# A change to a kernel

A Trainium2 kernel in Tile. Each change is traced through the code before it is run; then its result is given, and at the end why.

## The inputs

From the reference program:

~~~python
D_MODEL = 1024
BATCH = 1
SEQ = 512
DEPTH = 2
GRID_W = 64
CTX_LEN = 256
N_RET_HEADS = 4
RET_HEAD_DIM = 128
N_GLA_HEADS = 4
GLA_KEY_DIM = 64
GLA_VAL_DIM = 128
GLA_GATE_RANK = 16
GLA_GATE_NORM = 16.0
D_FF = 4 * D_MODEL
CHUNK = 64
ROPE_BASE = 10000.0
LN2 = 0.6931471805599453
EPS = 1e-6
RET_W = N_RET_HEADS * RET_HEAD_DIM
GLA_K = N_GLA_HEADS * GLA_KEY_DIM
GLA_V = N_GLA_HEADS * GLA_VAL_DIM
MIX_W = RET_W + GLA_V
IN_SPLITS = (RET_W, RET_W, RET_W, RET_W, GLA_K, GLA_K, GLA_V, GLA_V, GLA_GATE_RANK, GLA_GATE_RANK)
IN_W = 4 * RET_W + 2 * GLA_K + 2 * GLA_V + 2 * GLA_GATE_RANK
kernel_name = 'hybrid_retention_gla_dit_block'
_drawn_inputs = setup_inputs
def setup_inputs(seed: int = 0) -> dict:
    key = jax.random.key(seed)
    ks = jax.random.split(key, 17)
    f32 = jnp.float32
    def nrm(k, shape, s):
        return jax.random.normal(k, shape, f32) * s
    heads = jnp.arange(N_RET_HEADS, dtype=f32)
    base = jnp.stack([-(5.0 + heads) * LN2, -(5.5 + heads) * LN2], axis=0)
    ret_decay = base[None] + nrm(ks[8], (DEPTH, 2, N_RET_HEADS), 0.01)
    return {
        'x': nrm(ks[0], (BATCH, SEQ, D_MODEL), 1.0),
        'c': nrm(ks[1], (BATCH, D_MODEL), 1.0),
        'ctx': nrm(ks[2], (BATCH, CTX_LEN, D_MODEL), 1.0),
        'c_ctx': nrm(ks[3], (D_MODEL,), 1.0),
        'ada_w': nrm(ks[4], (DEPTH, D_MODEL, 6 * D_MODEL), 0.5 * D_MODEL ** -0.5),
        'ada_b': nrm(ks[5], (DEPTH, 6 * D_MODEL), 0.02),
        'norm1_g': 1.0 + nrm(ks[6], (DEPTH, D_MODEL), 0.02),
        'w_in': nrm(ks[7], (DEPTH, D_MODEL, IN_W), D_MODEL ** -0.5),
        'ret_decay': ret_decay,
        'gla_gate_up': nrm(ks[9], (DEPTH, 2, GLA_GATE_RANK, GLA_K), GLA_GATE_RANK ** -0.5),
        'gla_gate_b': nrm(ks[10], (DEPTH, 2, GLA_K), 0.1),
        'gla_norm_g': 1.0 + nrm(ks[11], (DEPTH, GLA_VAL_DIM), 0.02),
        'w_out': nrm(ks[12], (DEPTH, MIX_W, D_MODEL), MIX_W ** -0.5),
        'norm2_g': 1.0 + nrm(ks[13], (DEPTH, D_MODEL), 0.02),
        'w_mlp1': nrm(ks[14], (DEPTH, D_MODEL, D_FF), D_MODEL ** -0.5),
        'w_mlp2': nrm(ks[15], (DEPTH, D_FF, D_MODEL), D_FF ** -0.5),
        'final_g': 1.0 + nrm(ks[16], (D_MODEL,), 0.02),
    }
def setup_inputs(seed=0):
    import zlib
    import numpy as np
    out = dict(_drawn_inputs(seed))
    spreads = {}
    factors = {'norm1_g': 5.214,
     'gla_gate_b': 6.107,
     'gla_norm_g': 8.0,
     'norm2_g': 4.362,
     'final_g': 2.843}
    for name, (base, spread) in spreads.items():
        noise = np.random.default_rng([zlib.crc32(name.encode()), seed]).standard_normal(out[name].shape)
        drawn = base * np.exp(spread * noise) if base else spread * noise
        out[name] = jnp.asarray(drawn.astype(out[name].dtype))
    for name, factor in factors.items():
        out[name] = (out[name] * factor).astype(out[name].dtype)
    return out
~~~

## The kernel

This version passes the check below. Parts that the changes do not touch are left out, as marked.

~~~python
from contextlib import ExitStack
import numpy as np
import concourse.bass as bass
import concourse.tile as tile
from concourse import mybir
from concourse._compat import with_exitstack
F32 = mybir.dt.float32
F32R = mybir.dt.float32r
U8 = mybir.dt.uint8
AF = mybir.ActivationFunctionType
ALU = mybir.AluOpType
AX = mybir.AxisListType
P = 128
D = 1024
KK = D // P
LAT, CTX = 512, 256
T = LAT + CTX
NCH = T // P
DEPTH = 2
NH = 4
FF = 4096
EPS = 1e-6
GATE_NORM = 16.0
RET_SCALE = 128 ** -0.5
GLA_SCALE = 64 ** -0.5
UFF = 512
UT = UFF // P
NU = FF // UFF
WCOL = 1024
NSLOT = 36
NSPL = 6
NRAW = 4
AHEAD = 4
class Item:
    def __init__(self, name, fn, slabs=(), deps=(), ahead=AHEAD):
        self.name, self.fn, self.slabs, self.deps, self.ahead = name, fn, list(slabs), list(deps), ahead
class Chains:
    WIDTH = 3
    def __init__(self):
        self.live, self.queued, self.todo = [], [], []
    def start(self, gen):
        self.live.append(Chain(gen))
        self.live[-1].step()
        return self.live[-1]
    def queue(self, gen):
        self.todo.append(Chain(gen))
        return self.todo[-1]
    def tick(self):
        for c in self.live + self.queued:
            c.step()
        self.live = [c for c in self.live if not c.done]
        self.queued = [c for c in self.queued if not c.done]
        if self.todo and len(self.queued) < self.WIDTH:
            self.queued.append(self.todo.pop(0))
            self.queued[-1].step()
    def flush(self):
        while self.todo or self.queued:
            self.tick()
    def finish(self, chain):
        while not chain.done:
            self.tick()
# ... lines 62 to 70 left out
class Act:
    def __init__(self, hi, lo):
        self.hi, self.lo, self.made = hi, lo, []
# ... lines 74 to 77 left out
SCHEDULE = """
vg0 g0A g2A g1A
vg1 g0B g1B g2B
vg2 g1C g2C g0C
vr0 g0qk g1qk
vr1 g0S g0K g1S
vr2 g0D g1K tabs
gq1 g1D g0O g3A
gk1 g1O g0N g3B
g2qk qa0 g1N g3C
qb0 g2S g2K g3qk
ka0 g3S g3K g2D
kb0 g3D g2O
qa1 g3O g2N r11
qb1 r12 g3N
ka1 r13 r01
kb1 r1N r02
g5 r03 r31
g1 r32 r0N y5
g6 r33 y1 r21
g0 r22 y6 r3N
g3 r23 y0
# ... lines 100 to 105 stand in the diff
def build(ctx: ExitStack, tc, a):
    nc = tc.nc
    nc.scalar.preload_act_table_set("natural_log_exp_and_others")
    ctx.enter_context(tc.manual_schedule())
    const = ctx.enter_context(tc.tile_pool(name="const", bufs=1))
    wraw = ctx.enter_context(tc.tile_pool(name="wraw", bufs=NRAW))
    wspl = ctx.enter_context(tc.tile_pool(name="wspl", bufs=NSPL))
    tp = ctx.enter_context(tc.tile_pool(name="tab", bufs=1))
    mp = ctx.enter_context(tc.tile_pool(name="mp", bufs=NSLOT))
    tmp_pool = ctx.enter_context(tc.tile_pool(name="tmp", bufs=6))
    sp = ctx.enter_context(tc.tile_pool(name="small", bufs=2))
    dram = ctx.enter_context(tc.tile_pool(name="dram", bufs=1, space=bass.MemoryType.DRAM))
    ps = ctx.enter_context(tc.tile_pool(name="ps", bufs=7, space=bass.MemoryType.PSUM))
    psa = ctx.enter_context(tc.tile_pool(name="psa", bufs=1, space=bass.MemoryType.PSUM))
    ch = Chains()
    def bank(name):
        return ps.tile([P, 512], F32, tag="ps", name=name)
    def work(name, dt=F32):
        return mp.tile([P, T], dt, tag="m", name=name)
# ... lines 125 to 134 left out
    ALLG = [(0, LAT), (LAT, T)]
# ... lines 136 to 152 left out
    xs = [work(f"x_{kk}") for kk in range(KK)]
    def load_x(t0, t1):
        for kk in range(KK):
# ... lines 156 to 159 left out
    nc.vector.memset(ones_d, 1.0 / D)
# ... lines 161 to 177 left out
    class Slab:
        def __init__(self, src, name, engine=nc.vector):
            self.src, self.name, self.engine = src, name, engine
        def load(self):
            self.raw = wraw.tile([P, WCOL], F32, tag="raw", name=f"raw_{self.name}")
            nc.sync.dma_start(self.raw, self.src)
        def split(self):
            self.hi = wspl.tile([P, WCOL], F32R, tag="hi", name=f"hi_{self.name}")
            self.lo = wspl.tile([P, WCOL], F32R, tag="lo", name=f"lo_{self.name}")
            nc.scalar.copy(self.hi, self.raw)
            self.engine.tensor_sub(self.lo, self.raw, f32(self.hi))
    class RankSlab(Slab):
        def split(self):
            self.hi = wspl.tile([P, WCOL], F32R, tag="hi", name=f"hi_{self.name}")
            nc.scalar.copy(self.hi, self.raw)
            c = [t.rearrange("p (k m) -> p k m", m=P)[:, :, 32:64] for t in (self.hi, self.raw, f32(self.hi))]
            nc.vector.tensor_sub(*c)
    mod = [const.tile([P, 2, 48], F32, name=f"mod{l}") for l in range(DEPTH)]
    def ada_finish(l, pt, tiles, n, fold=1):
# ... lines 197 to 201 left out
        tt = bank(f"adat_{l}_{tiles[0]}")
# ... lines 203 to 205 left out
        src = tt.rearrange("p (j c m) -> p j c m", j=4, c=4)
        for i in range(fold * len(tiles)):
            f = tiles[i % len(tiles)]
            dst = mod[l][:, :, f : f + n // P]
            nc.vector.tensor_tensor(
                dst, src[:, 0 : n // P, i, 0:2].rearrange("p j v -> p v j"),
                dst if i >= len(tiles) else rep(adab[:, l, f : f + n // P], 2), op=ALU.add,
            )
    def ada_step(state, l, g, kk):
        if kk == 0:
            state["pt"] = psa.tile([P, 512], F32, tag="psa", name=f"ada_{l}_{g}")
        pt = state["pt"]
        w = state.pop("w", None)
        if w is None:
# ... lines 220 to 225 left out
        if kk == KK - 1:
            state["end", l, g] = ch.start(ada_finish(l, pt, [16 * g + 4 * c for c in range(4)], 512))
    def ada_load(l, g, kk):
        ws = []
        for i in range(2):
            w = wraw.tile([P, WCOL], F32, tag="raw", name=f"adaw_{l}_{g}_{kk}_{i}")
            c0 = g * 2048 + i * WCOL
            nc.sync.dma_start(w, a["ada_w"][l, kk * P : (kk + 1) * P, c0 : c0 + WCOL])
            ws.append(w)
        return ws
# ... lines 236 to 239 left out
    def ada_next():
        if ada_queue:
            l, g, kk = ada_queue.pop(0)
# ... lines 243 to 245 left out
    def ada_drain(l, g):
        while any(q[:2] == (l, g) for q in ada_queue):
            ada_next()
        ch.finish(ada_state["end", l, g])
# ... lines 250 to 253 left out
    def ada_sums(l):
        acc = tp.tile([P, 2, WCOL], F32, tag="rtab", name=f"adaacc_{l}")
        todo = [(u, kk) for u in range(6) for kk in range(KK)]
        def load(i):
            u, kk = todo[i]
            w = wraw.tile([P, WCOL], F32, tag="raw", name=f"adaw_{l}_{u}_{kk}")
            nc.sync.dma_start(w, a["ada_w"][l, kk * P : (kk + 1) * P, u * WCOL : (u + 1) * WCOL])
            return w
        nxt = load(0)
        for i, (u, kk) in enumerate(todo):
            w, nxt = nxt, load(i + 1) if i + 1 < len(todo) else None
            for v in range(2):
                c = cs[:, kk, v : v + 1]
                if kk == 0:
                    nc.vector.tensor_scalar(acc[:, v], w, c, None, op0=ALU.mult)
                else:
                    nc.vector.scalar_tensor_tensor(acc[:, v], w, c, acc[:, v], op0=ALU.mult, op1=ALU.add)
            yield
            if kk == KK - 1:
                pt = psa.tile([P, 512], F32, tag="psa", name=f"ada_{l}_{u}")
                for v in range(2):
                    for c in range(4):
                        nc.tensor.matmul(
                            pt[32 * c : 32 * c + 32, 0:256], onehot[:, v], acc[:, v, 256 * c : 256 * c + 256],
                            start=(v == 0), stop=(v == 1),
                        )
                ada_state["end", l] = ch.start(ada_finish(l, pt, [8 * u + 2 * c for c in range(4)], 256))
                yield
    QF = 256
    quarter_w = {}
# ... lines 284 to 290 stand in the diff
                    work(f"adaw0_{q}_{i}_{k}")[:, 0 : 2 * QF].rearrange("p (s f) -> p s f", s=2) for k in range(2)
                ]
            for k in range(2):
                kk = 2 * i + k
                src = a["ada_w"][0, kk * P : (kk + 1) * P, 0:2048].rearrange("p (s q f) -> p s q f", s=2, f=QF)
                nc.sync.dma_start(ws[k], src[:, :, q])
                quarter_w[q, kk] = ws[k]
    def quarter(q, middle=None, end=None):
        pt = psa.tile([P, 512], F32, tag="psa", name=f"ada0_{q}")
        for k2 in range(KK // 2):
            if k2 == 2 and middle:
                middle()
            for c in range(4):
                kk = 2 * k2 + c // 2
                nc.tensor.matmul(
                    pt[32 * c : 32 * c + 32, 0:QF], cs[:, kk, :], quarter_w[q, kk][:, c % 2],
                    start=(k2 == 0), stop=(k2 == KK // 2 - 1),
                )
# ... lines 309 to 317 stand in the diff
    quarter_load(2)
    quarter_load(3)
    def run(plan):
        order, last = [], {}
        for i, it in enumerate(plan):
            for s in it.slabs:
                if s not in last:
                    order.append(s)
                last[s] = i
        loaded = ready = 0
        def advance(i, upto):
            nonlocal loaded, ready
            upto = min(upto, len(order))
            while ready < upto:
                if ready >= NSPL and last[order[ready - NSPL]] >= i:
                    break
                while loaded < min(ready + NRAW - 2, len(order)):
                    order[loaded].load()
                    loaded += 1
                order[ready].split()
                ready += 1
        need = 0
        for i, it in enumerate(plan):
            for s in it.slabs:
                need = max(need, order.index(s) + 1)
            advance(i, need + it.ahead)
            assert ready >= need, it.name
            it.fn()
            ch.tick()
            if it.slabs:
                advance(i + 1, need + AHEAD)
# ... lines 349 to 361 stand in the diff
            xh, xl = acts[k].hi[:, t0:t1], acts[k].lo[:, t0:t1]
            w = slice(c0 + k * P, c0 + k * P + P)
            if isinstance(slab, RankSlab):
# ... lines 365 to 371 stand in the diff
            self.name, self.ssum, self.out, self.sums, self.late = name, None, [None] * KK, [], []
        def square(self, kk, t0, t1, first):
            if self.ssum is None:
                self.ssum = work(f"ssum_{self.name}")
            x, ssum = xs[kk][:, t0:t1], self.ssum[:, t0:t1]
            if first:
                nc.scalar.activation(ssum, x, AF.Square)
                return
            sq = temp(f"sq_{self.name}_{kk}_{t0}")[:, 0 : t1 - t0]
            nc.scalar.activation(sq, x, AF.Square)
            yield
            nc.vector.tensor_add(ssum, ssum, sq)
        def add_square(self, *args):
            self.sums.append(ch.start(self.square(*args)))
        def late_square(self, kk, t0, t1):
            sq = temp(f"sq_{self.name}_{kk}_{t0}")[:, 0 : t1 - t0]
            nc.scalar.activation(sq, xs[kk][:, t0:t1], AF.Square)
            self.late.append(sq)
        def stat(self, t0, t1):
            for c in self.sums:
                ch.finish(c)
            pt = bank(f"st_{self.name}_{t0}")
# ... lines 394 to 407 left out
        def apply(self, kk, l, shift, v, t0, t1):
            hh, hl = self.out[kk].hi[:, t0:t1], self.out[kk].lo[:, t0:t1]
# ... lines 410 to 417 left out
        def apply_all(self, l, shift, v, t0, t1, ks=range(KK)):
            for kk in ks:
                if self.out[kk] is None:
                    self.out[kk] = Act(
                        work(f"hh_{self.name}_{kk}", F32R), work(f"hl_{self.name}_{kk}", F32R)
                    )
            for kk in ks:
                c = ch.queue(self.apply(kk, l, shift, v, t0, t1))
                self.out[kk].made.append((t0, t1, c))
# ... lines 427 to 429 left out
            op0=ALU.mult, op1=ALU.add,
        )
    norm0 = Norm("n1_0")
    def squares(t0, t1, late=KK):
        for kk in range(KK):
            if kk < late:
                norm0.add_square(kk, t0, t1, kk == 0)
            else:
                norm0.late_square(kk, t0, t1)
            if kk:
                ch.tick()
    def fill(n):
        pt = bank(f"fill{n}")
        for _ in range(n):
            nc.tensor.matmul(pt[:, 0:P], ones_d, ones_d, start=True, stop=True)
    def quarter_norm(q, groups):
        for t0, t1 in groups:
            norm0.apply_all(0, 0, int(t0 > 0), t0, t1, (2 * q, 2 * q + 1))
# ... lines 448 to 461 stand in the diff
        quarter_end(0, end)
        fill(20)
        sl0[0].split()
# ... lines 465 to 472 stand in the diff
        end = quarter(1)
        quarter_norm(0, ALLG[1:])
        quarter_end(1, end)
        quarter_norm(1, ALLG)
        start_project(0, ALLG[1:])
        quarter_step(2)
        quarter_finish(2)
    def quarter_step(q):
        quarter_chain[q] = quarter(q)
        start_project(q - 1, ALLG)
    def quarter_finish(q):
        quarter_end(q, quarter_chain[q])
        quarter_norm(q, ALLG)
        for _ in range(6):
            ch.tick()
    late = {}
    def load_late():
        for name, shape in (("delta", [P, P]), ("ramp", [P, 2, P]), ("cosT", [P, LAT]), ("sinT", [P, LAT])):
            late[name] = load_const(name, shape)
    nrd = DEPTH * 2 * NH
    seg = const.tile([P, T], U8, name="seg")
    maskb = const.tile([P, NCH, P], U8, name="maskb")
    lgam = const.tile([P, nrd], F32, name="lgam")
    lgneg = const.tile([P, nrd], F32, name="lgneg")
    g128 = const.tile([P, nrd], F32, name="g128")
    kdec = const.tile([P, nrd], F32, name="kdec")
# ... lines 499 to 526 left out
    def layer(l, norm):
        both = l < DEPTH - 1
        GQ = ALLG if both else LATG
# ... lines 530 to 533 left out
        w_in = a["w_in"][l]
        pre = f"L{l}."
        tabs = {}
        def start():
            raw = temp(f"upraw_{l}")
            nc.sync.dma_start(raw, a["upw"][l])
            upw = tabs["upw"] = tp.tile([P, NH, P], F32R, tag="upw", name=f"upw_{l}")
# ... lines 541 to 543 left out
            tabs["ret"] = tp.tile([P, NH, 3, P], F32, tag="rtab", name=f"rtab_{l}")
        def tables(h):
            gf, gb = l * 2 * NH + h, l * 2 * NH + NH + h
            rtab = tabs["ret"]
# ... lines 548 to 554 left out
        sl = [(Slab if j else RankSlab)(w_in[j], f"wi{l}_{j}") for j in range(29)]
        def feat(j, name, groups, evac):
            def fn():
                for t0, t1 in groups:
                    pt = bank(f"ps_{name}_{t0}")
                    project(pt, sl[j], 0, act, t0, t1)
                    evac(pt[:, 0 : t1 - t0], t0, t1)
            return fn
        items = {}
        def block(name, fn, slabs):
            items[name] = Item(pre + name, fn, slabs)
        def stage(name, fn, *deps):
            items[name] = Item(pre + name, fn, (), deps)
        def d_evac(p_, t0, t1):
            if t0 == 0:
                tabs["d"] = work(f"dT_{l}", F32R)
            d = tabs["d"]
            nc.scalar.copy(d[:, t0:t1], p_)
            nc.vector.tensor_sub(d[64:96, t0:t1], p_[64:96], f32(d[64:96, t0:t1]))
        gq, gk = [None] * NH, [None] * NH
        def dup_evac(lst, hp2, nm, sc):
            def ev(p_, t0, t1):
                for i in range(2):
                    h = 2 * hp2 + i
                    if t0 == 0:
# ... lines 580 to 586 stand in the diff
            return ev
        def gq_evac(hp2):
            return dup_evac(gq, hp2, "gq", GLA_SCALE)
        def gk_evac(hp2):
            return dup_evac(gk, hp2, "gk", 1.0)
        def gqk_blocks(hp2):
            block(f"gq{hp2}", feat(1 + hp2, f"gq{l}_{hp2}", GQ, gq_evac(hp2)), [sl[1 + hp2]])
            block(f"gk{hp2}", feat(3 + hp2, f"gk{l}_{hp2}", ALLG, gk_evac(hp2)), [sl[3 + hp2]])
        def tok_blocks(nm, j0, vt, center):
            def mk(c2):
                def fn():
                    if c2 == 0:
                        vt[:] = [chunks(work(f"{nm}_{l}_{h}")) for h in range(NH)]
                    for c in (2 * c2, 2 * c2 + 1):
                        pt = bank(f"ps_{nm}{l}_{c}")
                        t0 = c * P
                        for kk in range(KK):
                            s = sl[j0 + kk // 2]
                            c0 = (kk % 2) * 512
                            act[kk].ready(ch, t0, t0 + P)
                            xh, xl = act[kk].hi, act[kk].lo
                            mm3(
                                pt, xh[:, t0 : t0 + P], xl[:, t0 : t0 + P], s.hi[:, c0 : c0 + 512],
                                s.lo[:, c0 : c0 + 512], kk == 0, kk == KK - 1,
# ... lines 611 to 625 left out
        on = [None] * 8
# ... lines 627 to 630 left out
        def head_norm(idx, gain, sq):
            for t0, t1 in GQ:
                pt = bank(f"hs_{l}_{idx}_{t0}")
# ... lines 634 to 637 left out
            if gain is None:
# ... lines 639 to 641 left out
        def gla(h):
# ... lines 643 to 645 left out
            hp2 = h // 2
            def gA():
                t, la = st["t"], st["la"] = work(f"gt_{nm}"), work(f"gl_{nm}")
                for t0, t1 in ALLG:
                    pt = bank(f"pgl_{nm}_{t0}")
                    p_ = pt[:, 0 : t1 - t0]
                    nc.tensor.matmul(p_, tabs["upw"][:, h], tabs["d"][:, t0:t1], start=True, stop=True)
# ... lines 653 to 678 left out
            def qk():
                q, k = gq[h], gk[h]
                nc.vector.tensor_mul(q[:, 0:NT], q[:, 0:NT], st["t"][:, 0:NT])
                nc.vector.tensor_mul(k, k, st["la"])
            def K():
                kt = st["kt"] = gk[h]
                pts = [bank(f"pkt_{nm}_{c0}") for c0, c1 in CG]
# ... lines 686 to 690 left out
            def S():
# ... lines 692 to 694 left out
                for c0, c1 in CQ:
                    pf, pb = bank(f"psf_{nm}_{c0}"), bank(f"psb_{nm}_{c0}")
                    pts.append((pf, pb))
                    for c in range(c0, c1):
                        t = slice(c * P, (c + 1) * P)
                        for r_, pp in ((slice(0, 64), pf), (slice(64, 128), pb)):
                            nc.tensor.matmul(pp[:, (c - c0) * P : (c - c0 + 1) * P], gk[h][r_, t], q[r_, t], start=True, stop=True)
# ... lines 702 to 707 left out
            def Dd():
# ... lines 709 to 711 left out
                pts = [bank(f"pds_{nm}_{c0}") for c0, c1 in CG]
# ... lines 713 to 736 left out
            def O():
                q = gq[h]
                pts = [bank(f"po_{nm}_{c0}") for c0, c1 in CQ]
# ... lines 740 to 751 left out
            stage(n_ + "qk", qk, n_ + "C", f"gq{hp2}", f"gk{hp2}")
            stage(n_ + "S", S, n_ + "qk")
            stage(n_ + "K", K, n_ + "qk")
            stage(n_ + "D", Dd, n_ + "K", n_ + "S", "vg2")
            stage(n_ + "O", O, n_ + "D")
            stage(n_ + "N", lambda: head_norm(4 + h, glag[:, l : l + 1], st["am"]), n_ + "O")
        rot = {}
        def rot_blocks(hp2):
            for nm, j in (("q", 13 + 4 * hp2), ("k", 15 + 4 * hp2)):
                groups = GQ if nm == "q" else ALLG
                def ev(part, nm=nm):
                    def fn(p_, t0, t1):
                        dst = rot.get((nm, hp2))
                        if dst is None:
                            dst = rot[(nm, hp2)] = [work(f"r{nm}_{l}_{hp2}_{i}") for i in range(2)]
# ... lines 767 to 778 left out
                        for i in range(2):
                            r_ = slice(64 * i, 64 * i + 64)
                            w = temp(f"rw_{l}_{hp2}_{nm}{i}")
# ... lines 782 to 785 left out
                block(f"{nm}a{hp2}", feat(j, f"{nm}a{l}_{hp2}", groups, ev(0)), [sl[j]])
                block(f"{nm}b{hp2}", feat(j + 1, f"{nm}b{l}_{hp2}", groups, ev(1)), [sl[j + 1]])
        def ret(h):
            st = {}
            nm = f"{l}_{h}"
            hp2, i = h // 2, h % 2
            gf, gb = l * 2 * NH + h, l * 2 * NH + NH + h
            def R1():
                q, k = rot[("q", hp2)][i], rot[("k", hp2)][i]
                pr = st["pr"] = work(f"pr_{nm}")
                sc = [bank(f"prs_{nm}_{c0}") for c0, c1 in CQ]
# ... lines 797 to 800 left out
                tr = [bank(f"prk_{nm}_{c0}") for c0, c1 in CG]
# ... lines 802 to 804 left out
                for (c0, c1), pt in zip(CQ, sc):
                    nc.vector.scalar_tensor_tensor(
                        chunks(pr)[:, c0:c1], chunks(pt[:, 0 : (c1 - c0) * P]), RET_SCALE, rep(tabs["ret"][:, h, 0], c1 - c0),
                        op0=ALU.mult, op1=ALU.mult,
                    )
                kt = st["kt"] = [k, work(f"rkb_{nm}")]
# ... lines 811 to 814 left out
                qd = st["qd"] = [q, work(f"rqb_{nm}")]
                for d in (1, 0):
                    nc.gpsimd.tensor_tensor(
                        chunks(qd[d])[:, 0:nq], chunks(q)[:, 0:nq], rep(tabs["ret"][:, h, 1 + d], nq), op=ALU.mult
                    )
            def R2():
                st["s"] = [chunks(t) for t in st["kt"]]
                pts = {}
                for d in range(2):
                    for c0, c1 in reversed(CG):
                        pt = bank(f"prd_{nm}_{d}_{c0}")
# ... lines 826 to 844 left out
            def R3():
                pts = [bank(f"pro_{nm}_{c0}") for c0, c1 in CQ]
# ... lines 847 to 857 left out
            stage(n_ + "1", R1, f"qb{hp2}", f"kb{hp2}", "tabs")
            stage(n_ + "2", R2, n_ + "1", "vr2")
# ... lines 860 to 863 left out
        def gate_block(idx):
            def ev(p_, t0, t1):
                if t0 == 0:
                    sg[idx] = work(f"sg_{l}_{idx}")
# ... lines 868 to 876 left out
        def y_chain(idx, y):
            o = on[idx][:, 0:NT]
            nc.vector.tensor_mul(o, o, sg[idx][:, 0:NT])
            nc.scalar.copy(y.hi[:, 0:NT], o)
            yield
            nc.vector.tensor_sub(y.lo[:, 0:NT], o, f32(y.hi[:, 0:NT]))
        def y_stage(idx):
            def fn():
                y = ya[idx] = Act(work(f"yh_{l}_{idx}", F32R), work(f"yl_{l}_{idx}", F32R))
                y.made.append((0, NT, ch.start(y_chain(idx, y))))
            head = f"r{idx}N" if idx < 4 else f"g{idx - 4}N"
            stage(f"y{idx}", fn, head, f"g{idx}")
        tok_blocks("vg", 5, vg, False)
        tok_blocks("vr", 9, vr, True)
        gqk_blocks(1)
        for i in range(2):
            rot_blocks(i)
        for idx in range(KK):
            gate_block(idx)
        stage("tabs", lambda: [tables(h) for h in range(NH)])
        for h in range(NH):
            gla(h)
        for h in range(NH):
            ret(h)
        for idx in range(KK):
# ... lines 902 to 907 stand in the diff
                for j, _, groups, ev in firsts:
                    for t0, t1 in groups:
                        ev(acc0[j, t0][:, 0 : t1 - t0], t0, t1)
            plan = [
                Item(pre + "norm", start_norms, ahead=0),
                Item(pre + "q3", lambda: quarter_step(3), ahead=0),
                Item(pre + "q3n", lambda: quarter_finish(3), ahead=0),
                Item(pre + "q3p", lambda: start_project(3, ALLG), ahead=0),
                Item(pre + "head", head, ahead=4),
            ]
        else:
            done = []
            def together(i):
                todo = [(j, bank(f"ps_{nm}_1_{groups[i][0]}"), *groups[i], ev)
                        for j, nm, groups, ev in firsts if i < len(groups)]
                for kk in range(KK):
                    for j, pt, t0, t1, _ in todo:
                        project(pt, sl[j], 0, act, t0, t1, [kk], 0, KK - 1)
                    if kk == 5 and i == 0:
                        next_norm(norm, l, 1)
                done.extend(todo)
            def evacuate():
                while done:
                    _, pt, t0, t1, ev = done.pop(0)
                    ev(pt[:, 0 : t1 - t0], t0, t1)
            plan = [
                Item(pre + "start", start, ahead=0),
                Item(pre + "firsts0", lambda: together(0), [sl[j] for j in (0, 1, 3)], ahead=0),
# ... lines 936 to 943 stand in the diff
                assert seen.issuperset(it.deps), (nm, it.deps)
                plan.append(it)
                if nm == "vg0" and l == 0:
                    plan.append(Item("setup", setup))
                if it.slabs and l == 0:
                    plan.append(Item("ada", ada_first if nm == "vg0" else ada_next))
            seen.update(row)
        assert not items
        wo = [Slab(a["w_out"][l, j], f"wo{l}_{j}") for j in range(KK)]
        wo2 = {j: Slab(a["w_out"][l, j], f"wob{l}_{j}") for j in range(KK - NSPL)}
        if l:
            wo2[0].engine = nc.gpsimd
        TG = [(0, 0, LAT), (1, LAT, T)] if both else [(0, 0, 256), (0, 256, 512)]
        norm2 = Norm(f"n2_{l}")
        second = list(range(KK - NSPL, KK)) + list(range(KK - NSPL))
        korder = [5, 1, 6, 0, 3, 7, 2, 4]
        held = {}
        def wo_part(j, ks, g, slab):
            v, t0, t1 = TG[g]
            def fn():
                if ks[0] == korder[0]:
                    held[j, g] = bank(f"pwo_{l}_{j}_{g}")
                pt = held[j, g]
                project(pt, slab, 0, ya, t0, t1, ks, korder[0], korder[-1])
                if ks[-1] == korder[-1]:
                    residual(j, pt, l, 16, v, t0, t1)
                    norm2.add_square(j, t0, t1, j == (second[0] if g else 0))
            return fn
        def reload():
            for kk in range(KK):
                xs[kk] = work(f"x{l}_{kk}")
                nc.gpsimd.dma_start(xs[kk][:, 0:NT], spill[kk] if l else a["xT"][kk])
        def n2_stat(g):
            def fn():
# ... lines 978 to 982 left out
                norm2.stat(TG[g][1], TG[g][2])
                norm2.apply_all(l, 24, *TG[g])
                if g:
                    ch.flush()
            return fn
        if l == 0:
            plan.append(Item("ada1", lambda: ada_drain(0, 1)))
        plan.append(Item("reload", reload))
        NE = 4
        for j in range(NE):
            plan.append(Item(f"wo{j}", wo_part(j, korder[:6], 0, wo[j]), [wo[j]]))
        for j in range(NE):
            plan.append(Item(f"wo{j}", wo_part(j, korder[6:], 0, wo[j]), [wo[j]]))
        for j in range(NE, KK):
            plan.append(Item(f"wo{j}", wo_part(j, korder, 0, wo[j]), [wo[j]]))
        for i, j in enumerate(second):
            s = wo[j] if j >= KK - NSPL else wo2[j]
            plan.append(Item(f"wo{j}b", wo_part(j, korder, 1, s), [s]))
            if i == 0:
                plan.append(Item("n2stat0", n2_stat(0)))
        m1 = [Slab(a["w_mlp1"][l, j], f"m1_{l}_{j}") for j in range(FF // P)]
        if l:
            for j in (1, 3):
                m1[j].engine = nc.gpsimd
        m2 = [[Slab(a["w_mlp2"][l, u, jp], f"m2_{l}_{u}_{jp}") for jp in range(KK // 2)] for u in range(NU)]
        hid = {}
        nxt = Norm(f"n1_{l + 1}")
        def m1_chain(a_, pt, name, t0, t1):
            r = temp(f"relu_{name}")[:, 0 : t1 - t0]
            nc.scalar.activation(r, pt[:, 0 : t1 - t0], AF.Relu)
            nc.scalar.activation(a_.hi[:, t0:t1], r, AF.Square)
            nc.gpsimd.tensor_mul(r, r, r)
            yield
            nc.vector.tensor_sub(a_.lo[:, t0:t1], r, f32(a_.hi[:, t0:t1]))
        def m1_part(u, m, groups):
            j = u * UT + m
            def fn():
                if (u, m) not in hid:
                    hid[u, m] = Act(work(f"hidh_{l}_{j}", F32R), work(f"hidl_{l}_{j}", F32R))
                for t0, t1 in groups:
                    pt = bank(f"pm1_{l}_{j}_{t0}")
                    project(pt, m1[j], 0, norm2.out, t0, t1)
                    c = ch.start(m1_chain(hid[u, m], pt, f"{l}_{j}_{t0}", t0, t1))
                    hid[u, m].made.append((t0, t1, c))
            return fn
        def m2_part(u, jps, groups, last):
            def fn():
                hs = [hid[u, m] for m in range(UT)]
                todo = []
                for jp in jps:
                    for jj in range(2):
                        for v, t0, t1 in groups:
                            todo.append((2 * jp + jj, m2[u][jp], jj * 512, v, t0, t1))
                for i in range(0, len(todo), 4):
                    pts = [bank(f"pm2_{l}_{u}_{j}_{t0}") for j, s, c0, v, t0, t1 in todo[i : i + 4]]
                    for ks in (range(0, UT - 1), range(UT - 1, UT)):
                        for pt, (j, s, c0, v, t0, t1) in zip(pts, todo[i : i + 4]):
                            project(pt, s, c0, hs, t0, t1, ks)
                    for pt, (j, s, c0, v, t0, t1) in zip(pts, todo[i : i + 4]):
                        residual(j, pt, l, 40, v, t0, t1)
                        if last and not both and t0 and j >= KK - 2:
                            nxt.late_square(j, t0, t1)
                        elif last:
# ... lines 1046 to 1049 left out
        whole = ALLG if both else LATG
        vwhole = [(v, t0, t1) for v, (t0, t1) in enumerate(whole)]
        g0, g1 = [TG[0][1:]], [TG[1][1:]]
# ... lines 1053 to 1057 left out
        def m1_item(u, m, groups=whole):
            plan.append(Item(f"m1.{u}.{m}", m1_part(u, m, groups), [m1[u * UT + m]]))
            if u:
                plan.append(Item("ada", mlp_ada))
        def m2_item(u, jps, groups=vwhole, last=False):
            plan.append(Item(f"m2.{u}.{jps}", m2_part(u, jps, groups, last), [m2[u][jp] for jp in jps]))
            if not last:
                plan.append(Item("ada", mlp_ada))
        early = [(0, m) for m in range(UT)] + [(1, 0)] * l
        for i, (u, m) in enumerate(early):
            m1_item(u, m, g0)
            if i == 1 + l:
                plan.append(Item("n2stat1", n2_stat(1)))
        for u, m in early:
            m1_item(u, m, g1)
# ... lines 1073 to 1082 left out
        for g in range(2):
            for jps in ([0], [1], [2], [3]) if both or g else ([0, 1], [2], [3]):
                m2_item(NU - 1, jps, TG[g : g + 1], True)
                if g == 1 and jps == [0]:
                    plan.append(Item("nx0", lambda: next_norm(nxt, l + 1, 0)))
        return plan, nxt
    def next_norm(nxt, l, g):
        if l < DEPTH:
            if g == 0:
                for _ in ada_state["sums"]:
                    pass
                ch.finish(ada_state["end", l])
                nxt.scales(l, 8, n1g)
            nxt.stat(*ALLG[g])
            nxt.apply_all(l, 0, g, *ALLG[g])
            if g:
                ch.flush()
            return
        t0, t1 = 256 * g, 256 * g + 256
        pooled = (0, 1) if g else ()
        for kk in pooled:
# ... lines 1104 to 1119 left out
        for c in [ch.queue(out(kk)) for kk in order]:
            if g:
                ch.finish(c)
    plan, norm = [], norm0
    for l in range(DEPTH):
        items, norm = layer(l, norm)
        plan += items
    plan.append(Item("end", lambda: next_norm(norm, DEPTH, 1)))
# ... lines 1128 to 1134 left out
    ang = np.concatenate([ang, ang], 0).astype(np.float32)
    p = np.arange(P, dtype=np.float32)
    sgn = np.ones((P, 2), np.float32) / np.float32(GATE_NORM)
    sgn[64:, 0] *= -1
    sgn[:64, 1] *= -1
    ramp = np.stack([p + 1, P - p])
    return {
        "cosT": np.cos(ang), "sinT": np.sin(ang), "ident": np.eye(P, dtype=np.float32),
        "delta": p[None] - p[:, None], "ramp": np.broadcast_to(ramp[None], (P, 2, P)),
        "pcol": np.stack([P - 1 - p, p], 1), "sgn": sgn,
    }
def _slabs(w, cols):
    k, n = w.shape
    return w.reshape(k // P, P, n // cols, cols).transpose(2, 1, 0, 3)
def _layout(inputs):
    g = {k: np.asarray(v) for k, v in inputs.items()}
    f = {}
    xT = np.concatenate([g["x"][0], g["ctx"][0]], 0).T
    f["xT"] = xT.reshape(KK, P, T)
    f["cvec"] = np.stack([g["c"][0].reshape(KK, P).T, g["c_ctx"].reshape(KK, P).T], 1)
    f["ada_w"] = g["ada_w"]
    f["adab"] = g["ada_b"].reshape(DEPTH, 48, P).transpose(2, 0, 1)
    f["n1g"] = g["norm1_g"].reshape(DEPTH, KK, P).transpose(2, 0, 1)
    f["n2g"] = g["norm2_g"].reshape(DEPTH, KK, P).transpose(2, 0, 1)
    f["fing"] = g["final_g"].reshape(KK, P).T
    f["glag"] = g["gla_norm_g"].T
    gb = g["gla_gate_b"].reshape(DEPTH, 2, NH, 64)
    f["gateb"] = gb.transpose(1, 3, 0, 2).reshape(P, DEPTH, NH)
    f["rdec"] = np.broadcast_to(g["ret_decay"].reshape(1, -1), (P, DEPTH * 2 * NH))
    up = np.zeros((DEPTH, 32, NH, P), np.float32)
    gu = g["gla_gate_up"].reshape(DEPTH, 2, 16, NH, 64)
    for d in range(2):
        up[:, 16 * d : 16 * d + 16, :, 64 * d : 64 * d + 64] = gu[:, d]
    f["upw"] = np.concatenate([up] * 4, 1).reshape(DEPTH, P, NH * P)
    w = g["w_in"]
    q0, k0, v0, g0, gq0, gk0, gv0, gg0, d0 = 0, 512, 1024, 1536, 2048, 2304, 2560, 3072, 3584
    tiles = []
    for l in range(DEPTH):
        wl = w[l]
        dpad = np.concatenate([wl[:, d0 : d0 + 32]] * 4, 1)
        cols = [dpad] + [wl[:, o + 128 * i : o + 128 * i + 128] for o in (gq0, gk0) for i in range(2)]
        ts = [_slabs(c, P)[0].reshape(P, WCOL) for c in cols]
        def moving(o):
            s = _slabs(wl[:, o : o + 512], 512)[0]
            return [s[:, 2 * q : 2 * q + 2].reshape(P, WCOL) for q in range(4)]
        ts += moving(gv0) + moving(v0)
        i1 = np.concatenate([np.arange(32), 64 + np.arange(32)])
        for pr in range(2):
            for o in (q0, k0):
                for part in (i1, i1 + 32):
                    idx = np.concatenate([o + (2 * pr + h) * 128 + part for h in range(2)])
                    ts.append(_slabs(wl[:, idx], P)[0].reshape(P, WCOL))
        for o in (g0, gg0):
            ts += [_slabs(wl[:, o + 128 * i : o + 128 * i + 128], P)[0].reshape(P, WCOL) for i in range(4)]
        tiles.append(np.stack(ts))
    f["w_in"] = np.stack(tiles)
    f["w_out"] = np.stack([_slabs(g["w_out"][l], P).reshape(KK, P, WCOL) for l in range(DEPTH)])
    f["w_mlp1"] = np.stack([_slabs(g["w_mlp1"][l], P).reshape(FF // P, P, WCOL) for l in range(DEPTH)])
    m2 = g["w_mlp2"].reshape(DEPTH, NU, UFF // P, P, KK // 2, 2, P)
    f["w_mlp2"] = m2.transpose(0, 1, 4, 3, 5, 2, 6).reshape(DEPTH, NU, KK // 2, P, WCOL)
    f.update(_constants())
    return {k: np.ascontiguousarray(v) for k, v in f.items()}
def kernel(**inputs):
    import concourse.bacc as _bacc
    from concourse.bass_utils import run_bass_kernel_spmd as _run
    arrays = _layout(inputs)
    nc = _bacc.Bacc("TRN2", target_bir_lowering=False, num_devices=1)
    a = {
        k: nc.dram_tensor(f"in_{k}", v.shape, mybir.dt.from_np(v.dtype), kind="ExternalInput").ap()
        for k, v in arrays.items()
    }
    a["out"] = nc.dram_tensor("out", (KK, P, LAT), F32, kind="ExternalOutput").ap()
    with tile.TileContext(nc) as tc:
        build(tc, a)
    r = _run(nc, [{f"in_{k}": v for k, v in arrays.items()}], core_ids=[0])
    o = r.results[0]["out"]
    return np.ascontiguousarray(o.reshape(D, LAT).T).reshape(1, LAT, D)
~~~

## The check

Each version is built for the chip and then run in the instruction-level simulator with its race detector on. The run must end, and the outputs must be finite and agree with the reference within bounds. A version can fail by a data race, a semaphore race, a deadlock, NaN or inf, wrong values, a read of memory that it has not written, or a refusal by the build. The simulator fills memory that was never written with NaN and refuses most reads of bytes that still belong to an earlier tile. Tile gives a tile its slot at its first write; tiles of one tag take their slots in the order in which the code first writes them, while other ready work may be reordered; a deadlock over slots is found when the kernel is built.

## Change 1, to the kernel above

~~~diff
--- before.py
+++ after.py
@@ -100,6 +100,32 @@
 g7 y3 r2N
 g2 y7
 g4 y2
+y4
+"""
+SCHEDULE0 = """
+vg0 g0A g2A g1A
+vg1 g0B g1B g2B
+vg2 g1C g2C g0C
+vr0 g0qk g1qk
+vr1 g0S g0K g1S
+vr2 g0D g1K tabs
+gq1 g1D g0O g3A
+qa0 g1O g0N g3B
+g2qk qb0 g1N g3C
+ka0 g2S g2K g3qk
+kb0 g3S g3K g2D
+qa1 g3D g2O
+qb1 g3O g2N r11
+ka1 r12 g3N
+kb1 r13 r01
+g5 r1N r02
+g1 r03 r31
+g6 r32 r0N y5
+g0 r33 y1 r21
+g3 r22 y6 r3N
+g7 r23 y0
+g2 y3 r2N
+g4 y7 y2
 y4
 """
 @with_exitstack
@@ -284,7 +310,7 @@
     def quarter_load(q):
         for i in range(KK // 2):
             if q % 2 == 0:
-                w = wspl.tile([P, 2, 2, QF], F32, tag="lo", name=f"adaw0_{q}_{i}")
+                w = wspl.tile([P, 2, 2, QF], F32, tag="hi" if q == 2 and i > 1 else "lo", name=f"adaw0_{q}_{i}")
                 ws = [w[:, 0], w[:, 1]]
             else:
                 ws = [
@@ -309,9 +335,9 @@
         if end:
             end()
         return ch.start(ada_finish(0, pt, [2 * q, KK + 2 * q], QF, 2))
-    sl0 = {j: (RankSlab if j == 0 else Slab)(a["w_in"][0, j], f"wi0_{j}") for j in (0, 1, 3)}
+    sl0 = {j: (RankSlab if j == 0 else Slab)(a["w_in"][0, j], f"wi0_{j}") for j in (0, 1, 3, 4)}
     quarter_load(0)
-    for j in (0, 1, 3):
+    for j in (0, 1, 3, 4):
         sl0[j].load()
     load_x(LAT, T)
     quarter_load(1)
@@ -349,13 +375,14 @@
     def split(src, hi, lo):
         nc.scalar.copy(hi, src)
         nc.vector.tensor_sub(lo, src, f32(hi))
-    def mm3(out, wh, wl, xh, xl, first, last):
-        nc.tensor.matmul(out, wh, xh, start=first, stop=False)
-        nc.tensor.matmul(out, wh, xl, start=False, stop=False)
-        nc.tensor.matmul(out, wl, xh, start=False, stop=last)
+    def mm3(out, wh, wl, xh, xl, first, last, **kw):
+        nc.tensor.matmul(out, wh, xh, start=first, stop=False, **kw)
+        nc.tensor.matmul(out, wh, xl, start=False, stop=False, **kw)
+        nc.tensor.matmul(out, wl, xh, start=False, stop=last, **kw)
     def project(pt, slab, c0, acts, t0, t1, ks=None, first=0, last=None):
         ks = range(len(acts)) if ks is None else ks
         last = len(acts) - 1 if last is None else last
+        kw = {"skip_group_check": True} if first is None else {}
         out = pt[:, 0 : t1 - t0]
         for k in ks:
             acts[k].ready(ch, t0, t1)
@@ -365,7 +392,7 @@
                 nc.tensor.matmul(out, slab.hi[:, w], xh, start=k == first, stop=False)
                 nc.tensor.matmul(out, slab.hi[:, w], xl, start=False, stop=k == last)
             else:
-                mm3(out, slab.hi[:, w], slab.lo[:, w], xh, xl, k == first, k == last)
+                mm3(out, slab.hi[:, w], slab.lo[:, w], xh, xl, k == first, k == last, **kw)
         ch.tick()
     class Norm:
         def __init__(self, name):
@@ -448,14 +475,20 @@
     def quarter_end(q, chain):
         ch.finish(chain)
         norm0.scales(0, 8, n1g, 2 * q, 2 * q + 2)
-    START = (0, 1, 3)
+    START = (0, 1, 3, 4)
     acc0, quarter_chain = {}, {}
     def start_project(q, groups):
         for j in START:
             for t0, t1 in groups:
-                if q == 0:
-                    acc0[j, t0] = bank(f"ps0_{j}_{t0}")
-                project(acc0[j, t0], sl0[j], 0, norm0.out, t0, t1, (2 * q, 2 * q + 1), 0, KK - 1)
+                shared = t0 and j in START[1::2]
+                if q == 0 and shared:
+                    acc0[j, t0] = acc0[START[START.index(j) - 1], "bank"][:, t1 - t0 : 2 * (t1 - t0)]
+                elif q == 0:
+                    pt = bank(f"ps0_{j}_{t0}")
+                    acc0[j, t0] = pt[:, 0 : t1 - t0]
+                    if t0:
+                        acc0[j, "bank"] = pt
+                project(acc0[j, t0], sl0[j], 0, norm0.out, t0, t1, (2 * q, 2 * q + 1), None if shared else 0, KK - 1)
     def start_norms():
         squares(0, LAT)
         end = quarter(0, lambda: norm0.stat(0, LAT))
@@ -465,8 +498,8 @@
         quarter_norm(0, ALLG[:1])
         for _ in range(4):
             ch.tick()
-        sl0[1].split()
-        sl0[3].split()
+        for j in START[1:]:
+            sl0[j].split()
         squares(LAT, T, 5)
         start_project(0, ALLG[:1])
         norm0.stat(LAT, T)
@@ -580,7 +613,7 @@
                         lst[h] = work(f"{nm}_{l}_{h}")
                     for d in range(2):
                         dst, src = lst[h][64 * d : 64 * d + 64, t0:t1], p_[64 * i : 64 * i + 64]
-                        if i and l == 0 and hp2 == 0:
+                        if i and l == 0 and (hp2 == 0 or lst is gk):
                             nc.vector.tensor_scalar(dst, src, sc, None, op0=ALU.mult)
                         else:
                             nc.scalar.mul(dst, src, sc)
@@ -902,6 +935,8 @@
             y_stage(idx)
         firsts = ((0, "d", ALLG, d_evac), (1, "gq0", GQ, gq_evac(0)), (3, "gk0", ALLG, gk_evac(0)))
         if l == 0:
+            firsts += ((4, "gk1", ALLG, gk_evac(1)),)
+        if l == 0:
             def head():
                 start()
                 load_late()
@@ -936,8 +971,10 @@
                 Item(pre + "firsts1", lambda: together(1), [sl[j] for j in (0, 3)]),
                 Item(pre + "firsts", evacuate),
             ]
-        seen = {"d", "gq0", "gk0"}
-        for line in SCHEDULE.split("\n")[1:-1]:
+        seen = {"d", "gq0", "gk0"} | ({"gk1"} if l == 0 else set())
+        if l == 0:
+            items.pop("gk1")
+        for line in (SCHEDULE if l else SCHEDULE0).split("\n")[1:-1]:
             row = line.split()
             for nm in row:
                 it = items.pop(nm)
~~~

### Trace

1. The hunks, in order:
   - `SCHEDULE0` is added for layer 0. It has no `gk1`, and rows 1 to 7 equal those of `SCHEDULE`.
   - `quarter_load`: for q == 2, i > 1, the tile moves from tag "lo" to tag "hi" in `wspl`.
   - `sl0` gains slab 4, which adds one "raw" tile, one "hi" and one "lo".
   - `mm3` takes `**kw`, and `project` passes it a `kw`. `first=None` means no matmul has `start`, and it sets `skip_group_check`.
   - `START` gains 4. The 256-column groups of 0 and 1, and of 3 and 4, share a PSUM bank.
   - The split loop now covers 1, 3, 4.
   - `dup_evac`: odd heads of gk go to VectorE in layer 0.
   - `firsts` gains `gk1`, `seen` gains it, and `items` loses it.

2. PSUM count. `ps` has 7 banks. Four banks hold j = 0, 1, 3, 4 at t0 = 0. At t0 = 512, j = 0 and j = 3 take one each. That is 6 accumulators, as before (3 × 2), which leaves one for `adat`. At `norm0.stat(LAT, T)` four accumulators are live. This closes.

3. Do the shared halves index correctly? `START[1::2]` is (1, 4). For j = 1 the partner is `START[0]` = 0; for j = 4 it is `START[2]` = 3. The slice `[:, 256:512]` lies in the bank. `acc0[j, "bank"]` is set in the same loop just before the partner needs it. `head` slices `[:, 0:256]` of the 256-column view, which is legal.

4. Do the written-bits survive? For q = 0, t0 = 512, j = 0 issues k = 0 with `start=True`. That clears the bits of the whole 2 KiB bank on all four quadrants, since the weight has 128 columns. Matmuls complete in program order, as the Trainium skill's TensorE page says. Then j = 1 writes columns 256:512 with `start=False`, finds clear bits, overwrites, and sets them. Later k add. No second start falls in that bank: j = 0 with k = 2..7 has `k == first` false. This is the PSUM page's first idiom, with disjoint columns. The shared half passes `skip_group_check` through `mm3`; slabs 1 and 4 are not `RankSlab`, so they reach that call. This closes.

5. ScalarE and VectorE read the two halves of one bank in `head`. Both halves are views of one tile, and same-bank accesses of two engines within a tensor are serialized. No collision is found.

6. `wspl` slots, 6 per tag. "hi": two quarter-2 tiles plus hi of 0, 1, 3, 4 makes 6. "lo": four quarter-0 tiles plus two quarter-2 tiles makes 6; lo of 1, 3, 4 come after `quarter(0)` has read its four. Both fit. A [2,2,256] fp32 tile is 4 KiB per partition, equal to [1024] fp32.

7. `wraw`: raw of 0, 1, 3, 4 fill `NRAW` = 4. They are split in `start_norms`, and no slab loads before `head`. This closes.

8. Row dependencies of `SCHEDULE0`; `seen.update(row)` runs after the row, so a dependency must be in an earlier row. g3A/B/C are rows 7/8/9, g3qk 10, g3S and g3K 11, g3D 12, g3O 13, g3N 14. g2qk is row 9 and needs gq1 (7) and gk1 (seen). r11 is in row 13 after qb0 and kb0. r31 is in row 17 after qb1 (13) and kb1 (15). y5 (18), y1 (19), y6 (20), y0 (21), y3 (22), y7 and y2 (23), y4 (24) each follow their gate and N. All assertions hold, and `items` ends empty.

9. Tag "m", 36 slots. Early phase: x 8 + quarter 1 8 + quarter 3 8 + ssum 1 + out of quarter 0 4 = 29, then 33 with out of quarter 1. It falls as quarter 1's weights are consumed. No growth here.

10. `gk1` is now evacuated in `head`: `lst[h] = work(...)` for h = 2, 3. Their first later use is `g2qk` (row 9) and `g3qk` (row 10). Formerly they began at row 8. So two more slots are held through rows 1 to 7. Do they fit? Live after `head`: norm out hi and lo 16 (the gate blocks still read them), d 1 (g3A reads it in row 7), gq0 2, gk0 2, gk1 2 = 23.

11. Row 1: vg0 makes four tiles: 27. g0A, g2A, g1A each make `work(f"gt_{nm}"), work(f"gl_{nm}")`: 33. Both are read in `qk` through `st["t"]` and `st["la"]`, so rows 2 and 3 do not release them on the printed lines.

12. Row 4 is `vr0 g0qk g1qk`. At `c2 == 0`, vr0 makes four more `work` tiles for the heads: 33 + 4 = 37, against `NSLOT = 36`. Before the change the same point was 35. The gt and gl tiles of heads 0 and 1 are read last in g0qk and g1qk, written after vr0. vg is read by O, d by g3A, gq0 and gk0 by the later gla stages, gk1 by rows 9 and 10. Nothing in the 36 is free before g0qk.

13. Could g0qk go ahead and free a slot? `nc.vector.tensor_mul` in `qk` needs only g0C and the head tiles, so it is not data-dependent on vr0. `manual_schedule` is on, and ScalarE and VectorE queues are strict FIFO. If vr0's centring evacuation has a VectorE write into the 37th tile, g0qk sits behind it and the wait closes on itself. Only an evacuation wholly on ScalarE would escape. The evacuation lines are left out (611 to 625). `advance` adds no split after vr0: slabs 8 and 9 split before it, and slab 10 breaks on `last` of a vr slab.

14. A second point on the same pool: after g0qk and g1qk, 33 remain. If S keeps one work tile per head (its lines are left out; `st["am"]` names it), row 5 gives 35. Then gq1 in row 7 gives 37 before g0O and g3A's last read of d. By the same count the old schedule reached 36 at gk1 in row 8: 35, then +2 gq1 would be formed from 33, −2 at g0O, +2 g3A, −1 d, +2 gk1. It fit exactly. This supports the count without proving it.

15. Weighing. The shared bank is sound, and the tag moves and row order close. What remains is the slot total for "m": two tiles live seven rows earlier while rows 1 to 7 are untouched, giving 37 over 36 at vr0, with the releasing reads written later. That forecasts a slot deadlock at build. The doubt is the unseen engine of the vr evacuation and how far ready work may pass.

Verdict before the run: it deadlocks (chance of passing: 35 in 100).

### Result

The version deadlocked.

~~~text
DeadlockException: Deadlock detected!
Tile vr_0_3_1123 (needed by I-1155, InstTensorScalarPtr from kernel.py::651) is waiting for a slot of tag 'm' of pool 'mp' (bufs=36); all of that tag's slots are held by dT_0_737, gk_0_0_752, gk_0_1_755, gk_0_2_762, gk_0_3_765, gl_0_0_880, gl_0_1_904, gl_0_2_892, gq_0_0_742, gq_0_1_745, gt_0_0_879, gt_0_1_903, gt_0_2_891, hh_n1_0_0_313, hh_n1_0_1_315, hh_n1_0_2_424, hh_n1_0_3_426, hh_n1_0_4_541, hh_n1_0_5_543, hh_n1_0_6_633, hh_n1_0_7_635, hl_n1_0_0_314, hl_n1_0_1_316, hl_n1_0_2_425, hl_n1_0_3_427, hl_n1_0_4_542, hl_n1_0_5_544, hl_n1_0_6_634, hl_n1_0_7_636, vg_0_0_784, vg_0_1_785, vg_0_2_786,  [cut]
Tile raw_wi0_16_1392 (needed by I-1393, InstDMACopy from kernel.py::209) is waiting for a slot of tag 'raw' of pool 'wraw' (bufs=4); all of that tag's slots are held by adaw_0_1_4_0_1268, adaw_0_1_4_1_1270, raw_wi0_14_1114, raw_wi0_15_1386.
If the tiles on a line above must be live at the same time, raise bufs= for their tag or give some of them another tag.
  line 1244, in kernel: with tile.TileContext(nc) as tc:
~~~

## Trying a fix

Step 12: `vr_0_3` is the 37th tile of tag 'm'; the visible 32 holders, before the cut, match its count. Writing g0qk ahead of vr0 frees two slots. Step 14's slip is mended by gq1 following g3A, likewise qa0 following g0N. The 'raw' wait follows.

~~~diff
--- before.py
+++ after.py
@@ -107,9 +107,9 @@
 vg1 g0B g1B g2B
 vg2 g1C g2C g0C
-vr0 g0qk g1qk
+g0qk vr0 g1qk
 vr1 g0S g0K g1S
 vr2 g0D g1K tabs
-gq1 g1D g0O g3A
-qa0 g1O g0N g3B
+g1D g0O g3A gq1
+g1O g0N qa0 g3B
 g2qk qb0 g1N g3C
 ka0 g2S g2K g3qk
~~~

By the count, vr0 reaches 35, g1qk leaves 33, two S stages likely give 35, gq1 reaches 36 and qa0 35. Later qa1 and ka1 each likely reach 36, with no slot spare. Row dependencies and slab order hold. The S, D and O lines are left out, so one unseen tile would deadlock again; a fault in values may also be hidden. Passing is more likely than not. Chance of passing: 77 in 100.

The patched version deadlocked.

~~~text
DeadlockException: Deadlock detected!
Tile vr_0_3_1125 (needed by I-1157, InstTensorScalarPtr from kernel.py::651) is waiting for a slot of tag 'm' of pool 'mp' (bufs=36); all of that tag's slots are held by dT_0_737, gk_0_0_752, gk_0_1_755, gk_0_2_762, gk_0_3_765, gl_0_0_880, gl_0_1_904, gl_0_2_892, gq_0_0_742, gq_0_1_745, gt_0_0_879, gt_0_1_903, gt_0_2_891, hh_n1_0_0_313, hh_n1_0_1_315, hh_n1_0_2_424, hh_n1_0_3_426, hh_n1_0_4_541, hh_n1_0_5_543, hh_n1_0_6_633, hh_n1_0_7_635, hl_n1_0_0_314, hl_n1_0_1_316, hl_n1_0_2_425, hl_n1_0_3_427, hl_n1_0_4_542, hl_n1_0_5_544, hl_n1_0_6_634, hl_n1_0_7_636, vg_0_0_784, vg_0_1_785, vg_0_2_786,  [cut]
Tile raw_wi0_16_1392 (needed by I-1393, InstDMACopy from kernel.py::209) is waiting for a slot of tag 'raw' of pool 'wraw' (bufs=4); all of that tag's slots are held by adaw_0_1_4_0_1268, adaw_0_1_4_1_1270, raw_wi0_14_1116, raw_wi0_15_1386.
[cut]
~~~

### A second try, on top of the first

The first try fell short. The same fourth vr tile, `vr_0_3_1125`, still waits, and `gt_0_0` and `gl_0_0` are still listed as held although g0qk is now written first. So its premise, shared with step 12, that qk reads them last was wrong; later gla stages likely use them, on left-out lines. The list is cut after `vg_0_2`. Before vr0 live 16 norm tiles, d, two gq, four gk, six gt and gl, four vg: 33, and four more make 37. The early gk1 set this off. One repair is to write vr0 only after tiles are released, without relying on qk. Placing gq1 first, then vr0 after g3A, does so. Later rows of `SCHEDULE0` also advance writers past releases, so they regain the order of `SCHEDULE`. The 'raw' wait likely follows.

~~~diff
--- before.py
+++ after.py
@@ -107,24 +107,24 @@
 vg1 g0B g1B g2B
 vg2 g1C g2C g0C
-g0qk vr0 g1qk
-vr1 g0S g0K g1S
-vr2 g0D g1K tabs
-g1D g0O g3A gq1
-g1O g0N qa0 g3B
-g2qk qb0 g1N g3C
-ka0 g2S g2K g3qk
+gq1 g0qk g1qk
+g0S g0K g1S
+g0D g1K tabs
+g1D g0O g3A vr0
+vr1 g1O g0N g3B
+vr2 g2qk qa0 qb0 g1N g3C
+g2S g2K g3qk ka0
 kb0 g3S g3K g2D
-qa1 g3D g2O
+g3D g2O qa1
 qb1 g3O g2N r11
-ka1 r12 g3N
+r12 g3N ka1
 kb1 r13 r01
-g5 r1N r02
-g1 r03 r31
-g6 r32 r0N y5
-g0 r33 y1 r21
-g3 r22 y6 r3N
-g7 r23 y0
-g2 y3 r2N
-g4 y7 y2
+r1N r02 g5
+r03 r31 g1
+r32 r0N y5 g6
+r33 y1 r21 g0
+r22 y6 r3N g3
+r23 y0 g7
+y3 r2N g2
+y7 g4 y2
 y4
 """
~~~

gq1 brings 33 to 35. Until vr0 the live set is the old schedule's plus gk1 and gq1, less four vr tiles. After vr0 it equals the passing version's set after gk1, and later tiles are first written in that version's order. This holds whichever left-out line frees gt and gl. Slab order stays within `NSPL`. New risks are bank or raw waits from moving vr past the gla stages, and a hidden value fault; passing looks likely. Chance of passing: 82 in 100.

The patched version passed the check.

The run confirms that the reordered `SCHEDULE0` builds and computes right values, shared bank included; it was not run on a chip. The patch cures the fault. `gk1` stays early; rows 5 and 6 lose their vr projections, and the later rows most of their shift. Try 1's "frees two slots" was false: vr0 still found none. Try 2's later readers are a guess, and its restored later rows were not tested alone. Its live set until vr0 is exact for rows 4 to 6 only: rows 1 to 3 hold the old set plus gk1, and in row 7 the old schedule has gq1 too. The later rows did not regain the whole order of `SCHEDULE`: qb0, kb0, qb1 and kb1 stay earlier, while the a blocks, which make the `rot` tiles, are back in its order. Delaying g2A is another place, untested.

## Why change 1 failed

The count of step 12 stands, but its account of the releases does not. With both multiplications of g0qk written ahead of vr0, the two head-0 tiles that they read were still held, and the same vr tile found no slot. So moving qk forward is no release that vr0 can count on. Likely a later gla stage still uses them, on lines left out.

The deciding rule comes from the check's text and the message: a tile takes its slot at its first write, in written order, and gives it back only after its last use. A wait whose release is held up behind it cannot end.

What protected these lines before was `gk1` in row 8: two fewer tiles were live at vr0, which left 35. The passing order needs no knowledge of the left-out lines: in rows 1 to 3 it holds two tiles more than the old schedule, 33 by the count; from row 4 until vr0 it holds no more than that schedule did, and it writes vr0 after g0O and g3A.

On a chip. The build stops while the instructions are being ordered, so no program exists and nothing reaches a chip.

The trace in hindsight. Steps 10 to 12 decided it: their sums agree with the holders named. The statement of step 12 that gt and gl are last read in qk is not borne out by the first try.

Step 13 rested on left-out evacuation lines. The message shows that the blocked instruction is a TensorScalarPtr, likely on VectorE, and that no ready work freed a slot. But the step also took over the release in qk: g0qk written ahead freed no slot, so whether it could pass the wait did not matter, and the escape for an evacuation wholly on ScalarE is unsupported.

Step 14 started from the same release in qk and guessed that S adds one work tile per head. No run confirms its 37 in row 7, since gq1 in the patched version stands in row 4. The shared bank of steps 3 to 5 ran in the patched version and passed.

To carry over. When a change makes tiles earlier but leaves their last readers where they were, add up the live tiles of that tag at each later first write before the old creation point, and compare the peak with `bufs`. Count on a release only where its last reader is on a line that can be seen and is not held up behind that write; otherwise keep each live set within one that is known to fit.
